# A change to a kernel

A Trainium2 kernel in Tile. Each change is traced through the code before it is run; then its result is given, and at the end why.

## The inputs

From the reference program:

~~~python
D_MODEL = 1024
BATCH = 1
SEQ = 1024
DEPTH = 2
DEC_BATCH = 8
DEC_SEQ = 1
PAST_LEN = 8192
PAGE_SIZE = 128
N_MIXERS = 2
N_CONV_LAYERS = (DEPTH + 1) // 2
N_RWKV_LAYERS = DEPTH // 2
N_META = 16
CONV_WIDTH = 31
CONV_BUF = CONV_WIDTH - 1
HEAD_SIZE = 64
N_HEADS = D_MODEL // HEAD_SIZE
D_FF = 4 * D_MODEL
DECAY_LORA = 64
AAA_LORA = 64
GATE_LORA = 128
RMS_EPS = 1e-6
LN_EPS = 1e-5
GN_EPS = 64e-5
L2_EPS = 1e-12
kernel_name = "hybrid_conformer_conv_rwkv7_step"
_drawn_inputs = setup_inputs
def setup_inputs(seed: int = 0) -> dict:
    key = jax.random.key(seed)
    ks = iter(jax.random.split(key, 64))
    D = D_MODEL
    NC = N_CONV_LAYERS
    NR = N_RWKV_LAYERS
    def nrm(shape, scale):
        return jax.random.normal(next(ks), shape, jnp.float32) * scale
    def uni(shape, lo, hi):
        return jax.random.uniform(next(ks), shape, jnp.float32, lo, hi)
    return {
        "x_prompt": nrm((BATCH, SEQ, D), 1.0),
        "x_sample": nrm((DEC_BATCH, DEC_SEQ, D), 1.0),
        "state_conv": nrm((NC, DEC_BATCH, CONV_BUF, D), 0.5),
        "state_shift": nrm((NR, DEC_BATCH, D), 1.0),
        "state_wkv": nrm((NR, DEC_BATCH, N_HEADS, HEAD_SIZE, HEAD_SIZE), 0.3),
        "meta_tokens": nrm((N_META, D), 1.0),
        "norm_mix": 1.0 + nrm((DEPTH, D), 0.05),
        "norm_mlp": 1.0 + nrm((DEPTH, D), 0.05),
        "norm_final": 1.0 + nrm((D,), 0.05),
        "conv_w_pw1": nrm((NC, D, 2 * D), D ** -0.5),
        "conv_b_pw1": nrm((NC, 2 * D), 0.02),
        "conv_w_dw": nrm((NC, CONV_WIDTH, D), CONV_WIDTH ** -0.5),
        "conv_b_dw": nrm((NC, D), 0.02),
        "conv_ln_g": 1.0 + nrm((NC, D), 0.05),
        "conv_ln_b": nrm((NC, D), 0.02),
        "conv_w_pw2": nrm((NC, D, D), D ** -0.5),
        "conv_b_pw2": nrm((NC, D), 0.02),
        "rwkv_x_mix": uni((NR, 6, D), 0.0, 1.0),
        "rwkv_w_r": nrm((NR, D, D), D ** -0.5),
        "rwkv_w_k": nrm((NR, D, D), D ** -0.5),
        "rwkv_w_v": nrm((NR, D, D), D ** -0.5),
        "rwkv_w_o": nrm((NR, D, D), D ** -0.5),
        "rwkv_w0": uni((NR, D), -3.0, 1.0),
        "rwkv_w1": nrm((NR, D, DECAY_LORA), 0.5 * D ** -0.5),
        "rwkv_w2": nrm((NR, DECAY_LORA, D), 0.5 * DECAY_LORA ** -0.5),
        "rwkv_a0": nrm((NR, D), 0.1),
        "rwkv_a1": nrm((NR, D, AAA_LORA), 0.5 * D ** -0.5),
        "rwkv_a2": nrm((NR, AAA_LORA, D), 0.5 * AAA_LORA ** -0.5),
        "rwkv_g1": nrm((NR, D, GATE_LORA), D ** -0.5),
        "rwkv_g2": nrm((NR, GATE_LORA, D), GATE_LORA ** -0.5),
        "rwkv_k_k": 0.85 + nrm((NR, D), 0.05),
        "rwkv_k_a": 1.0 + nrm((NR, D), 0.05),
        "rwkv_r_k": nrm((NR, N_HEADS, HEAD_SIZE), 0.1),
        "rwkv_gn_g": 1.0 + nrm((NR, D), 0.05),
        "rwkv_gn_b": nrm((NR, D), 0.02),
        "w_mlp_in": nrm((DEPTH, D, D_FF), D ** -0.5),
        "w_mlp_out": nrm((DEPTH, D_FF, D), D_FF ** -0.5),
    }
def setup_inputs(seed=0):
    import zlib
    import numpy as np
    out = dict(_drawn_inputs(seed))
    spreads = {}
    factors = {'conv_b_pw1': 2.681, 'conv_ln_b': 3.063, 'rwkv_gn_g': 3.55, 'rwkv_gn_b': 8.0}
    for name, (base, spread) in spreads.items():
        noise = np.random.default_rng([zlib.crc32(name.encode()), seed]).standard_normal(out[name].shape)
        drawn = base * np.exp(spread * noise) if base else spread * noise
        out[name] = __import__('jax').numpy.asarray(drawn.astype(out[name].dtype))
    for name, factor in factors.items():
        out[name] = (out[name] * factor).astype(out[name].dtype)
    return out
~~~

## The kernel

This version passes the check below. Parts that the changes do not touch are left out, as marked.

~~~python
# ... lines 1 to 5 stand in the diff
from concourse.masks import make_identity
F32 = mybir.dt.float32
F32R = mybir.dt.float32r
BF16 = mybir.dt.bfloat16
AF = mybir.ActivationFunctionType
ALU = mybir.AluOpType
AX = mybir.AxisListType
PSUM = bass.MemoryType.PSUM
P = 128
D = 1024
KT = D // P
DFF = 4096
META = 16
SEQ = 1024
DEC = 8
NP_TOK = META + SEQ
T = NP_TOK + DEC
CW = 31
CB = CW - 1
# ... lines 25 to 32 left out
G2 = [(16, 328), (344, 352), (696, 352)]
# ... lines 34 to 39 left out
def hybrid_step(tc, x_prompt, x_sample, state_conv, state_shift, state_wkv, meta_tokens,
# ... lines 41 to 49 left out
    ctx = ExitStack()
    with ctx:
        def pool(stack, name, bufs, **kw):
            return stack.enter_context(tc.tile_pool(name=name, bufs=bufs, reuse_waits="tile", **kw))
# ... lines 54 to 58 left out
        eps_t = consts.tile([P, 4], F32, name="eps_t")
# ... lines 60 to 103 left out
        def vec(name, i):
            c = col[name] + i
            return pvec[:, c:c + 1]
        cur = {}
        def open_tmp(stack, nmax, tag, bufs=3, stats=True, **kw):
            cur["n"] = cur["wide"] = nmax
            cur["tmp"] = pool(stack, f"tmp{tag}", bufs, **kw)
            if stats:
                cur["stat"] = pool(stack, f"stat{tag}", 1, **kw)
        def stat(name, tag, bufs, w=None):
            return cur["stat"].tile([P, w or cur["n"]], F32, name=name, tag=tag, bufs=bufs)
        def open_weights(stack, raw_bufs, bufs, tag):
            if raw_bufs:
                cur["raw"] = pool(stack, f"wraw{tag}", raw_bufs)
            cur["wsp"] = pool(stack, f"wsp{tag}", 1)
            cur["bufs"] = bufs
        kept_place = tc.keep_in_program_order
        def split(hi, lo, src, eng_lo):
            nc.scalar.copy(hi, src)
            return eng_lo.tensor_sub(lo, src, hi.bitcast(F32))
        def load_raw(src, shape, name):
            a, b = shape
            raw = cur["raw"].tile([P, 8 * P], F32, name=f"{name}_raw", tag="raw")
            nc.sync.dma_start(raw[:, :a * b].rearrange("p (a b) -> p a b", a=a), src)
            return raw
        def load_w(src, shape, name, eng_lo, tag="w", raw=None, keep=False):
# ... lines 130 to 138 stand in the diff
            step = 2 * P if eng_lo is nc.gpsimd else a * b
            for c in range(0, a * b, step):
                cs = slice(c, min(c + step, a * b))
                eng_lo.tensor_sub(lo[:, cs], raw[:, cs], hi[:, cs].bitcast(F32))
            v = lambda t: t[:, :a * b].rearrange("p (a b) -> p a b", a=a)
            return v(hi), v(lo)
        def col_src(w, m):
            return w[:, m * P:(m + 1) * P].rearrange("(k p) c -> p k c", p=P)
        def load_col(w, m, name, eng_lo, tag="w", keep=False):
            return load_w(col_src(w, m), (KT, P), name, eng_lo, tag, keep=keep)
        def blocks_of(raw):
            return raw.rearrange("p (a b) -> p a b", a=KT)
        def col_stream(cols, ahead):
            raws = {}
            for i in range(len(cols)):
                for j in range(i, min(i + ahead + 1, len(cols))):
                    if j not in raws:
                        raws[j] = load_raw(col_src(*cols[j][:2]), (KT, P), cols[j][2])
                yield blocks_of(raws.pop(i))
        def mm3(ps, w, act, first, last, onto=False):
# ... lines 159 to 165 stand in the diff
            ps = bank(f"ps_{name}")
            for k in range(KT):
                mm3(ps[:, :n], block_of(w, k), [tile_of(part, k)[:, :n] for part in act], k == 0, k == KT - 1)
                if fill and k == KT // 2 - 1:
                    fill()
            return ps
        def block_of(w, k):
            hi, lo = w[k // UK] if isinstance(w, list) else w
# ... lines 174 to 189 stand in the diff
            return [[pl.tile([P, nmax], F32R, name=f"{name}_{q}{k}", tag=f"act{q}{k}") for k in range(KT)] for q in "hl"]
        def new_act(pl, name, nmax, tag="act"):
            return (pl.tile([P, KT, nmax], F32R, name=f"{name}_h", tag=f"{tag}h"),
                    pl.tile([P, KT, nmax], F32R, name=f"{name}_l", tag=f"{tag}l"))
        def tt(name, tag):
            return cur["tmp"].tile([P, cur["n"]], F32, name=name, tag=tag)
        def mean_parts(src, n, name, square, tag="acc"):
            accs = []
            for i, eng in enumerate((nc.gpsimd, nc.vector)):
                acc = stat(f"acc_{name}{i}", f"{tag}{i}", 1)
                ks = range(i, KT, 2)
                for j, k in enumerate(ks):
                    if square:
                        d = tt(f"sq_{name}{k}", "t1") if j else acc
                        nc.scalar.activation(d[:, :n], src[:, k, :n], AF.Square)
                        d = d[:, :n]
                    else:
                        d = src[:, k, :n]
                    if j:
                        eng.tensor_add(acc[:, :n], acc[:, :n] if square or j > 1 else src[:, ks[0], :n], d)
                accs.append(acc)
            return accs
        def mean_bcast(accs, n, name):
            ps = bank(f"st_{name}", "x")
# ... lines 214 to 220 stand in the diff
                nc.scalar.activation(sq, src, AF.Square)
                i = k % len(engs)
                if k >= KT - 2:
                    out.append(sq)
                elif k < len(engs):
                    (out if own else first).append(sq)
# ... lines 227 to 233 stand in the diff
        def rstd_of(ps, n, eps_i, name, tag="rs", bufs=2):
            sd = stat(f"sd_{name}", "sd", 1)
            nc.scalar.activation(sd[:, :n], ps[:, :n], AF.Sqrt, bias=eps_t[:, eps_i:eps_i + 1])
            rs = stat(f"rs_{name}", tag, bufs)
            nc.vector.reciprocal(rs[:, :n], sd[:, :n])
            return rs
        def mlp_in(pl, hv, n, layer, name, sums):
            late = []
            def rs():
                if not late:
                    late.append(rstd_of(mean_bcast(sums, n, name), n, 0, name, "rsm", 2))
                return late[0]
            ah, al = (new_acts if layer else new_act)(pl, name, cur["wide"])
            if not layer:
                rs()
            for k in range(KT):
                g = vec("norm_mlp", layer * KT + k)
                hi, lo = tile_of(ah, k), tile_of(al, k)
                nc.scalar.activation(hi[:, :n], hv[:, k, :], AF.Copy, scale=g)
                nc.vector.scalar_tensor_tensor(lo[:, :n], hv[:, k, :], g, hi[:, :n].bitcast(F32),
                                               op0=ALU.mult, op1=ALU.subtract)
            return ah, al, rs
        def ranked(offset, gen):
            it = iter(gen)
            while True:
                with tc.high_priority(offset=offset):
                    try:
                        wait = next(it)
# ... lines 262 to 264 left out
        def filler(points, *streams):
            its = [(chain.from_iterable(gens), n) for gens, n in streams]
            seen = [0.0] * len(its)
            calls = [0]
            def fill():
                calls[0] += 1
                for i, (it, n) in enumerate(its):
                    while seen[i] < n * calls[0] / points:
                        seen[i] += next(it, n + 1)
            return fill, chain.from_iterable(it for it, _ in its)
        marks = {}
        MLP_POINTS = 6 * DFF // P
# ... lines 277 to 280 left out
        def mlp(layer, groups, lag, eng_w, eng_h, fill=None, done=None):
            w_in, w_out = w_mlp_in[layer], w_mlp_out[layer]
            nj = DFF // P
            hid = {}
# ... lines 285 to 291 left out
            def inp(j, w, group):
                gn, hv, n, ah, al, rs, hid_pool = group
                if j % 2 == 0:
                    hid[gn, j // 2] = [hid_pool.tile([P, 2, cur["wide"]], F32R, name=f"h{q}{layer}{gn}_{j}", tag=f"h{q}") for q in "hl"]
                hh, hl = hid[gn, j // 2]
# ... lines 297 to 303 left out
            def out(b, i, w, group):
                gn, hv, n, ah, al, rs, hid_pool = group
                hh, hl = hid[gn, b]
# ... lines 307 to 336 left out
            wo = list(load_out(nj // 2 - 1))
# ... lines 338 to 344 left out
        with ExitStack() as l0:
# ... lines 346 to 349 left out
            actp = [pool(l0, f"actp0{i}", 1) for i in range(2)]
# ... lines 351 to 362 left out
            def segments(g):
                c0, n = G0[g]
                out = []
                for c in range(0, n, P):
# ... lines 367 to 371 left out
                    lo, hi = max(a, META), min(b, NP_TOK)
# ... lines 373 to 395 left out
                st = cur["raw"].tile([P, D], F32, name=f"stg{i}", tag="raw")[:, :P]
# ... lines 397 to 406 left out
                wst = cur["raw"].tile([P, D], F32, name="wst", tag="raw")[:CW, :]
# ... lines 408 to 446 left out
            def pw1(g, act, fill, ready=()):
                n, npr = G0[g][1], prompt_of(g)
                ws = chain(ready, chain.from_iterable(pw1_weights(g, m) for m in range(len(ready) // 2, KT)))
# ... lines 450 to 464 left out
            def conv(g):
                n, ug = prompt_of(g), u[g]
                for pair in range(0, KT, 2):
                    ms = (pair, pair + 1)
                    acc = {m: psc.tile([P, 512], F32, name=f"cv{g}_{m}", tag="cv") for m in ms}
# ... lines 470 to 487 left out
            def conv_dec(c, c_col):
                sd = [decp.tile([P, D], F32, name=f"sdec{i}", tag="st", bufs=2)[:4 * CB, :] for i in range(2)]
# ... lines 490 to 525 left out
            MW = 6
# ... lines 527 to 529 left out
            def ln_silu(g):
# ... lines 531 to 550 left out
                rs = rstd_of(ps, n, 1, f"ln{g}")
# ... lines 552 to 568 left out
            def norm_out(g):
                c0, n = G0[g]
                hv = h[g][:, :, :n]
# ... lines 572 to 579 left out
                rs = mean_bcast(parts, n, f"d{g}")
                sd = stat(f"sd_d{g}", "sd", 1)
# ... lines 582 to 590 left out
            def post(g):
# ... lines 592 to 595 left out
                add, sums = square_sums(n, f"m0{g}", lambda k: u[g][:, k, :n], (nc.gpsimd, nc.vector), True)
                pw2(g, ln_act[g], add)
                hv = h[g][:, :, :n]
                ah, al, rs = mlp_in(actp[1], hv, n, 0, f"m0{g}", sums)
# ... lines 600 to 609 left out
                fill, rest = filler(MLP_POINTS, *streams)
# ... lines 611 to 614 left out
            with ExitStack() as s:
                TX = 32
                EARLY = 1
                xin = pool(s, "xin", 3)
                fill, rest = filler(8 * KT, ([ranked(CV0, conv(0)), ranked(CV0, ln_silu(0))], EARLY * (15 * KT // 2 + 2 + 2 * MW + KT)))
# ... lines 620 to 623 left out
                first = pw1_weights(0, 0)
# ... lines 625 to 651 left out
                own, prev = (xin.tile([P, D], F32, name=f"lr{s_}", tag="xt").rearrange("p (k c) -> p k c", k=KT) for s_ in "op")
# ... lines 653 to 676 left out
        def block_ind(w, name, view):
            nb = P // w
# ... lines 679 to 743 left out
        def second(parts, name):
            raw = lorap.tile([P, D], F32, name=name)
# ... lines 746 to 751 left out
        sst = cur["raw"].tile([P, D], F32, name="sst", tag="raw")
# ... lines 753 to 760 left out
            so = cur["raw"].tile([P, D], F32, name="so", tag="raw")
# ... lines 762 to 811 left out
        def proj(w, act, n, name, fill=None, at=(2, 5)):
# ... lines 813 to 818 left out
        sums = []
# ... lines 820 to 826 left out
                def add():
                    for j in range(4):
                        nc.tensor.matmul(pn[32 * j:32 * j + 32, :n // 4], head_sel(p), sq[:, n // 4 * j:n // 4 * (j + 1)],
                                         start=p == 0, stop=p == KT - 1, tile_position=(0, 32 * j))
# ... lines 831 to 856 left out
        def mixer_in(g, tick):
# ... lines 858 to 872 left out
            def narrow_w(name, srcs):
                out = []
                for q, src in enumerate(srcs):
                    raw = wide.tile([P, 4 * P], F32, name=nm(name, q) + "_raw", tag="wide")
# ... lines 877 to 923 left out
            def first():
# ... lines 925 to 1100 left out
                o = aside if aside is not None else wk.tile([P, 256], F32, name=f"tt{c}_{j}", tag="tt")[:B]
# ... lines 1102 to 1160 left out
        landed = set()
# ... lines 1162 to 1168 left out
        def chunk(c):
# ... lines 1170 to 1206 left out
            sw = w_([P, KT, HS], "sw", c)
# ... lines 1208 to 1240 left out
            fs = w_([P, KT, HS], "fs", c, "w1")
# ... lines 1242 to 1271 left out
        def invert():
            while invs:
                wait = next(invs[0], None)
# ... lines 1275 to 1326 left out
        def norm_gate():
# ... lines 1328 to 1362 left out
            for c in range(1, NCH, 2):
# ... lines 1364 to 1367 left out
                lo = META + (c - 1) * HS
                for hf in range(2):
                    rest = load_rest(hf, lo, P)
# ... lines 1371 to 1387 left out
            rest = load_rest(0, NP_TOK, DEC)
# ... lines 1389 to 1391 left out
            for hf in range(2):
                if hf:
                    rest = load_rest(hf, NP_TOK, DEC)
# ... lines 1395 to 1401 left out
        def norms_to(c):
            while st["normed"] < c:
                wait = next(ng, None)
# ... lines 1405 to 1407 left out
        def settle(c):
            while st["normed"] < c:
                advance(CHUNK_WAIT * NCH, c)
                next(ng)
        PACE = [0, 1.4, 1.3, 2.4]
        def tick(g, slow):
            invert()
            advance(PACE[g] * slow, NCH - 1)
            next(ng, None)
        in_order = lambda: tc.manual_schedule(engines={nc.tensor.engine})
        with in_order():
            shift_in()
            for _ in prepare(0):
                pass
            carry["keys"] = keys(0, lambda: None)
            for _ in range(KT + 1):
                next(carry["keys"])
            for g in range(4):
                mixer_in(g, lambda slow=1.0: tick(g, slow))
            for _ in range(4):
                tick(3, 1.0)
            carry["tail"]()
            invert()
            settle(-(-(sum(G2[0]) - META) // HS))
# ... lines 1432 to 1477 stand in the diff
                accs = mean_parts(hv, n, f"f{g}", True)
                yield 3
                for k in range(KT):
                    if k % 2:
                        nc.scalar.activation(hv[:, k, :], hv[:, k, :], AF.Copy, scale=vec("norm_final", k))
                    else:
                        nc.vector.tensor_scalar(hv[:, k, :], hv[:, k, :], vec("norm_final", k), None, op0=ALU.mult)
                    if k == 3:
                        yield 2
                starts = range(0, n, P)
                ps = bank(f"fs{g}", "x")
                for j, i in enumerate(starts):
                    w = min(P, n - i)
                    for q, acc in enumerate(accs):
                        nc.tensor.matmul(ps[:w, j:j + 1], acc[:, i:i + w], ones_d[:, 0:1], start=q == 0, stop=q == 1)
                ss = stat(f"os{g}", "os", 1, 4)
                whole = n // P
                for w, js in ((P, slice(0, whole)), (n % P, slice(whole, len(starts)))):
                    if js.stop > js.start:
                        nc.scalar.activation(ss[:w, js], ps[:w, js], AF.Sqrt, bias=eps_t[:w, 0:1])
                        nc.vector.reciprocal(ss[:w, js], ss[:w, js])
                yield 2
                for j, i in enumerate(starts):
                    w = min(P, n - i)
                    c = lo - META + i
                    np_ = max(0, min(w, SEQ - c))
                    ot = cur["raw"].tile([P, D], F32, name=f"ot{g}_{i}", tag="raw")
                    for hf in range(2):
                        pt = bank(f"pf{g}{i}{hf}", two if hf else "w" if two == "w" else "mm")
                        for q in range(4):
                            nc.tensor.transpose(pt[:w, q * P:(q + 1) * P], hv[:, hf * 4 + q, i:i + w], ident)
                        cs = slice(hf * 512, (hf + 1) * 512)
                        if hf:
                            nc.scalar.activation(ot[:w, cs], pt[:w, :], AF.Copy, scale=ss[:w, j:j + 1])
                        else:
                            nc.vector.tensor_scalar(ot[:w, cs], pt[:w, :], ss[:w, j:j + 1], None, op0=ALU.mult)
                    if np_:
                        nc.sync.dma_start(o_y_prompt[0, c:c + np_, :], ot[:np_, :])
                    if np_ < w:
                        nc.sync.dma_start(o_y_sample.rearrange("b t d -> (b t) d"), ot[np_:w, :])
                    yield 5
            def until(last):
                while st["done"] < last:
                    with tc.high_priority(offset=RE):
# ... lines 1522 to 1531 stand in the diff
                return (g, hv, n, *mlp_in(actp, hv, n, 1, f"m1{g}", sums), hidp)
            DL, DN, NL = 74, 96, 16
            wide, right = max(n for lo, n in G2[1:]), dict(side="right")
            def next_h():
                lw.close()
                residp2 = pool(l1, "resid2", 2, **right)
# ... lines 1538 to 1540 left out
            def late_start(n):
                for _ in range(n):
                    yield 1
            fill, rest = filler(2 * KT + MLP_POINTS,
                                ([until(NCH - 1), next_h()], FA * CHUNK_WAIT * (NCH - 1 - st["done"]) + INV),
                                ([late_start(DL), decode_step()], DL + DN), ([late_start(NL), norms_to(NCH)], NGA + NL))
            add, sums = sums_of(0)
            with in_order():
                load_h(0, residp, cur["wide"])
                mixer_out(0, actp, fill, add)
# ... lines 1551 to 1577 stand in the diff
                split(hi, lo, src, eng)
            def later_half(sums):
                norm1 = normed(1, sums)
                acts = new_acts(actp, "b2", wide)
                hi_lo["7"], hi_lo["3"] = ([t[i * UK:(i + 1) * UK] for t in acts] for i in range(2))
                for k in range(UK):
                    yield 1
                    norm1(k)
                    norm1(UK + k)
                    t3 = tt(f"t3_{k}", "t1")[:, :n]
                    nc.vector.tensor_sub(t3, f32_of[1][UK + k], f32_of[1][k])
# ... lines 1589 to 1600 stand in the diff
            def first_half(sums):
                norm2 = normed(2, sums)
                acts = new_acts(actp2, "b1", wide)
                hi_lo["1"], hi_lo["2"] = ([t[i * UK:(i + 1) * UK] for t in acts] for i in range(2))
                six = residp.tile([P, KT, wide], F32R, name="t2", tag="h")
                hi_lo["6"] = [[six[:, i * UK + k, :] for k in range(UK)] for i in range(2)]
                spare = [("ey", 3), ("eq", 1), ("ebv", 1), ("egt", 2)]
                five = [wn.tile([P, KT * HS], F32R, name=f"t1_{tag}{i}", tag=tag, bufs=b)[:, :n] for tag, b in spare for i in range(b)]
                five += [combp.tile([P, wide], F32R, name="t1_7")]
                four = [combp.tile([P, wide], F32R, name=f"t4_{i}") for i in range(KT)]
                hi_lo["5"], hi_lo["4"] = ([t[:UK], t[UK:]] for t in (five, four))
                a, b = f32_of[1], f32_of[2]
                for i in range(2):
                    for k in range(UK):
                        norm2(i * UK + k)
                        parted("12"[i], k, b[i * UK + k], nc.vector)
                for k in range(UK):
                    nc.vector.tensor_sub(a[k], a[k], b[k])
                    nc.vector.tensor_sub(a[UK + k], a[UK + k], a[k])
                    parted("6", k, a[UK + k], nc.vector)
                for k in range(UK):
                    nc.vector.tensor_sub(b[UK + k], b[UK + k], a[UK + k])
                    parted("4", k, b[UK + k], nc.gpsimd)
                for k in range(UK):
                    parted("5", k, a[k], nc.gpsimd)
# ... lines 1626 to 1637 stand in the diff
                    nc.vector.tensor_sub(s2, s1, a11)
                    nc.vector.tensor_sub(s4, a12, s2)
                    sums_w[s] = {"1": a11, "2": a12, "3": s4, "4": a22, "5": s1, "6": s2, "7": a21}
                return unit(sums_w[s][q], f"wi1_{s}_{q}")
            def evict(s, i, g, c):
                if (g, s) not in hid:
                    hid[g, s] = [HID[g].tile([P, 2, wide], F32R, name=f"h{q}1{g}_{s}", tag=f"h{q}") for q in "hl"]
# ... lines 1645 to 1688 stand in the diff
                    raws[s, u // 2] = load_raw(src, (2, 4 * P), f"wo1_{s}_{u // 2}").rearrange("p (a b) -> p a b", a=2)
                return unit(raws[s, u // 2][:, :, u % 2 * 2 * P:(u % 2 + 1) * 2 * P], f"wo1_{s}_{u}")
            def out(s, m, g, w):
                hh, hl_ = hid[g, s]
                ps = bank(f"out1_{s}_{g}_{m}")
                for j in range(2):
                    c = slice(m % 2 * P, (m % 2 + 1) * P)
                    mm3(ps[:, :n], [part[:, j, c] for part in w], (hh[:, j, :n], hl_[:, j, :n]), j == 0, j == 1)
                nc.vector.tensor_add(hl[g][:, m, :n], hl[g][:, m, :n], ps[:, :n])
            def outs(s):
                for u in range(KT // 2):
                    w = out_weight(s, u)
                    for g in G:
                        for m in (2 * u, 2 * u + 1):
                            out(s, m, g, w)
                            yield
            def take(it, count):
                for _ in range(count):
                    next(it, None)
# ... lines 1708 to 1730 stand in the diff
                s = NS - 1
                ws = []
                for q, o in zip(LAST, END):
                    if q == "3":
                        take(pend, 2 * KT)
# ... lines 1736 to 1742 stand in the diff
                fill, rest = filler(KT, ([final(G[0], "mm")], 24))
                for m in range(KT):
                    out(s, m, G[1], ws[m // 2])
                    fill()
            for it in (rest, final(G[1], "V")):
                for _ in it:
                    pass
_INS = ['x_prompt', 'x_sample', 'state_conv', 'state_shift', 'state_wkv', 'meta_tokens',
        'norm_mix', 'norm_mlp', 'norm_final', 'conv_w_pw1', 'conv_b_pw1', 'conv_w_dw', 'conv_b_dw',
        'conv_ln_g', 'conv_ln_b', 'conv_w_pw2', 'conv_b_pw2', 'rwkv_x_mix', 'rwkv_w_r', 'rwkv_w_k',
        'rwkv_w_v', 'rwkv_w_o', 'rwkv_w0', 'rwkv_w1', 'rwkv_w2', 'rwkv_a0', 'rwkv_a1', 'rwkv_a2',
# ... lines 1754 to 1758 left out
def kernel(**inputs):
    import numpy as _np
    import concourse.bacc as _bacc
    from concourse.bass_utils import run_bass_kernel_spmd as _run
    nc = _bacc.Bacc("TRN2", target_bir_lowering=False, num_devices=1)
    arrays, args = {}, []
    for name in _INS:
        a = _np.ascontiguousarray(inputs[name])
        arrays[f"in_{name}_dram"] = a
        args.append(nc.dram_tensor(f"in_{name}_dram", a.shape, mybir.dt.from_np(a.dtype), kind="ExternalInput").ap())
    for i, (shape, dtype) in enumerate(_OUTS):
        dt = mybir.dt.from_np(_np.dtype(dtype))
        args.append(nc.dram_tensor(f"out_{i}_dram", shape, dt, kind="ExternalOutput").ap())
# ... lines 1772 to 1775 left out
~~~

## The check

Each version is built for the chip and then run in the instruction-level simulator with its race detector on. The run must end, and the outputs must be finite and agree with the reference within bounds. A version can fail by a data race, a semaphore race, a deadlock, NaN or inf, wrong values, a read of memory that it has not written, or a refusal by the build. The simulator fills memory that was never written with NaN and refuses most reads of bytes that still belong to an earlier tile. Tile gives a tile its slot at its first write; tiles of one tag take their slots in the order in which the code first writes them, while other ready work may be reordered; a deadlock over slots is found when the kernel is built.

## Change 1, to the kernel above

~~~diff
--- before.py
+++ after.py
@@ -1,5 +1,5 @@
 from contextlib import ExitStack, nullcontext
-from itertools import chain
+from itertools import chain, cycle
 import concourse.bass as bass
 import concourse.tile as tile
 from concourse import mybir
@@ -130,9 +130,12 @@
             a, b = shape
             if raw is None:
                 raw = load_raw(src, shape, name)
-            nb = cur["bufs"][tag]
-            hi = cur["wsp"].tile([P, 8 * P], F32R, name=f"{name}_hi", tag=tag + "h", bufs=nb)
-            lo = cur["wsp"].tile([P, 8 * P], F32R, name=f"{name}_lo", tag=tag + "l", bufs=nb)
+            if "slot" in cur:
+                hi, lo = cur["slot"](name)
+            else:
+                nb = cur["bufs"][tag]
+                hi = cur["wsp"].tile([P, 8 * P], F32R, name=f"{name}_hi", tag=tag + "h", bufs=nb)
+                lo = cur["wsp"].tile([P, 8 * P], F32R, name=f"{name}_lo", tag=tag + "l", bufs=nb)
             cast = nc.scalar.copy(hi[:, :a * b], raw[:, :a * b])
             if keep:
                 kept_place(cast)
@@ -159,7 +162,7 @@
             nc.tensor.matmul(ps, w[0], act[0], start=first, stop=False, skip_group_check=onto)
             nc.tensor.matmul(ps, w[1], act[0], start=False, stop=False, skip_group_check=onto)
             nc.tensor.matmul(ps, w[0], act[1], start=False, stop=last, skip_group_check=onto)
-        UK, UB = KT // 2, 8
+        UK = KT // 2
         def bank(name, tag="mm"):
             return cur[tag].tile([P, 512], F32, name=name, tag=tag)
         def dense(w, act, n, name, fill=None):
@@ -174,16 +177,18 @@
             k = k % UK if isinstance(w, list) else k
             return hi[:, k, :], lo[:, k, :]
         def unit(src, name, keep=False):
-            hi, lo = (cur["units"].tile([P, UK, P], F32R, name=f"{name}_{q}", tag="u" + q, bufs=UB) for q in "hl")
+            if not cur.get("pair"):
+                cur["pair"] = [t[:, i * UK * P:(i + 1) * UK * P] for t in cur["slot"](name) for i in range(2)]
+            hi, lo = cur["pair"].pop(0), cur["pair"].pop(len(cur["pair"]) // 2)
             a, b = src.shape[1:]
-            hv, lv = (t.rearrange("p k c -> p (k c)").rearrange("p (a b) -> p a b", a=a) for t in (hi, lo))
+            hv, lv = (t.rearrange("p (a b) -> p a b", a=a) for t in (hi, lo))
             cast = nc.scalar.copy(hv, src)
             if keep:
                 kept_place(cast)
             step = 2 * P // b
             for i in range(0, a, step):
                 nc.gpsimd.tensor_sub(lv[:, i:i + step], src[:, i:i + step], hv[:, i:i + step].bitcast(F32))
-            return (hi, lo) if b == P else (hv, lv)
+            return hv, lv
         def tile_of(act, k):
             return act[k] if isinstance(act, list) else act[:, k]
         def new_acts(pl, name, nmax):
@@ -214,7 +219,7 @@
             for i, acc in enumerate(accs):
                 nc.tensor.matmul(ps[:, :n], ones_d, acc[:, :n], start=i == 0, stop=i == len(accs) - 1)
             return ps
-        def square_sums(n, name, place, engs, own=False):
+        def square_sums(n, name, place, engs, own=False, tag=None):
             out, first = [], []
             def add(k, src):
                 sq = place(k)
@@ -227,7 +232,7 @@
                 else:
                     a = b = out[i][:, :n] if i < len(out) else None
                     if a is None:
-                        out.append(stat(f"acc_{name}{i}", f"acc{i}", 1))
+                        out.append(stat(f"acc_{name}{i}", *(tag or (f"acc{i}", 1))))
                         a, b = out[i][:, :n], first[i]
                     engs[i].tensor_add(a, b, sq)
             return add, out
@@ -1432,46 +1437,55 @@
         ld.close()
         with ExitStack() as l1:
             open_tmp(l1, N2, "2", 3, False)
+            rings = [pool(l1, f"wsp{i}", 1) for i in "fs"]
             actp = pool(l1, "actp1", 1)
             cur["stat"] = pool(l1, "stat2", 1)
             residp = pool(l1, "resid1", 1)
             hidp = pool(l1, "hidp1", 2)
-            lf = ctx.enter_context(ExitStack())
-            open_weights(lf, 0, {"w": 5}, "f")
+            cur["ring"], cur["turn"] = (0, 0, 0, 0, 1), 0
+            def slot(name):
+                i = cur["ring"][cur["turn"] % len(cur["ring"])]
+                cur["turn"] += 1
+                return [rings[i].tile([P, 8 * P], F32R, name=f"{name}_{q}", tag="w" + q, bufs=(4, 1)[i]) for q in ("hi", "lo")]
+            cur["slot"] = slot
             hl = {}
             NGA, FA, FB, INV = 180, 1.5, 40, 24
             def load_h(g, residp, wide):
                 lo, n = G2[g]
                 hl[g] = residp.tile([P, KT, wide], F32, name=f"h1_{g}", tag="h")
                 nc.sync.dma_start(hl[g][:, :, :n], d_h[:, :, lo:lo + n])
-            def mixer_out(g, actp, fill, add):
+            def load_z(g, actp, after=lambda: None):
                 lo, n = G2[g]
-                h1 = hl[g]
-                def block(m):
-                    if not g:
-                        return load_col(rwkv_w_o[0], m, f"wo{g}_{m}", nc.gpsimd, keep=m > 0)
-                    raw = blocks_of(load_raw(col_src(rwkv_w_o[0], m), (KT, P), f"wo{g}_{m}"))
-                    return [unit(raw[:, i * UK:(i + 1) * UK], f"wo{g}_{m}_{i}", m > 0) for i in range(2)]
                 z = new_acts(actp, f"z{g}", cur["wide"])
-                ws, per = [], 8 * P // n
+                per = 8 * P // n
                 for p in range(0, KT, per):
                     t = cur["raw"].tile([P, 8 * P], F32, name=f"zr{g}{p}", tag="raw")
                     some = min(per, KT - p)
                     v = t[:, :some * n].rearrange("p (k t) -> p k t", k=some)
                     nc.sync.dma_start(v, d_z[:, p:p + some, lo:lo + n])
                     if p == 0:
-                        ws.append(block(0))
+                        after()
                     for i in range(some):
                         low = split(z[0][p + i][:, :n], z[1][p + i][:, :n], v[:, i], nc.vector)
                 scans.setdefault(4, low.ins)
-                ws.append(block(1))
+                return z
+            def wo_block(m, name):
+                return load_col(rwkv_w_o[0], m, f"wo{name}_{m}", nc.gpsimd, keep=m > 0)
+            def wo_product(g, m, w, z, fill, add):
+                n = G2[g][1]
+                h1 = hl[g]
+                ps = dense(w, z, n, f"oo{g}_{m}", fill)
+                nc.vector.tensor_add(h1[:, m, :n], h1[:, m, :n], ps[:, :n])
+                add(m, h1[:, m, :n])
+                fill()
+            def mixer_out(g, actp, fill, add):
+                ws = []
+                z = load_z(g, actp, lambda: ws.append(wo_block(0, g)))
+                ws.append(wo_block(1, g))
                 for m in range(KT):
                     if m + 2 < KT:
-                        ws.append(block(m + 2))
-                    ps = dense(ws.pop(0), z, n, f"oo{g}_{m}", fill)
-                    nc.vector.tensor_add(h1[:, m, :n], h1[:, m, :n], ps[:, :n])
-                    add(m, h1[:, m, :n])
-                    fill()
+                        ws.append(wo_block(m + 2, g))
+                    wo_product(g, m, ws.pop(0), z, fill, add)
             def final(g, two="w"):
                 lo, n = G2[g]
                 hv = hl[g][:, :, :n]
@@ -1522,10 +1536,10 @@
                         invert()
                         wait = next(rec)
                     yield (next(ng, None) or 1) if wait is None else wait
-            def sums_of(g):
+            def sums_of(g, tag=None):
                 n = G2[g][1]
                 return square_sums(n, f"m1{g}", lambda k: cur["tmp"].tile([P, cur["n"]], F32, name=f"sq{g}_{k}", tag="t2")[:, :n],
-                                   (nc.gpsimd, nc.vector))
+                                   (nc.gpsimd, nc.vector), tag=tag)
             def group(g, actp, hidp, sums):
                 n = G2[g][1]
                 hv = hl[g][:, :, :n]
@@ -1551,27 +1565,21 @@
                 mlp(1, [group(0, actp, hidp, sums)], 2, nc.gpsimd, nc.vector, fill)
                 for _ in rest:
                     pass
-            lf.close()
             cur["wide"] = wide
-            cur["units"] = pool(l1, "units", UB)
-            mixed_w = pool(l1, "mixw", 5)
             actp2, hidp2 = pool(l1, "actp2", 1, **right), pool(l1, "hidp2", 2, **right)
-            fill, rest = filler(2 * KT, ([final(0)], FB))
-            add, sums = sums_of(1)
-            with in_order():
-                mixer_out(1, actp, fill, add)
-            with in_order():
-                for _ in rest:
-                    pass
             combp = pool(l1, "combp", 1)
+            cur["turn"] = 0
             G, HID = (2, 1), {1: hidp, 2: hidp2}
             n = wide
             f32_of, hi_lo = {}, {}
             def normed(g, sums):
-                rs = rstd_of(mean_bcast(sums, n, f"m1{g}"), n, 0, f"m1{g}", "rsm", 2)
+                ps = mean_bcast(sums, n, f"m1{g}")
+                rs = stat(f"sd_m1{g}", "sd", 1)
+                nc.scalar.activation(rs[:, :n], ps[:, :n], AF.Sqrt, bias=eps_t[:, 0:1])
+                nc.vector.reciprocal(ps[:, :n], rs[:, :n])
                 tiles = [HID[g].tile([P, 2, wide], F32, name=f"nf{g}_{i}", tag="h" + "hl"[i % 2]) for i in range(KT // 2)]
                 f32_of[g] = [tiles[k // 2][:, k % 2, :n] for k in range(KT)]
-                return lambda k: nc.vector.scalar_tensor_tensor(f32_of[g][k], hl[g][:, k, :n], vec("norm_mlp", KT + k), rs[:, :n],
+                return lambda k: nc.vector.scalar_tensor_tensor(f32_of[g][k], hl[g][:, k, :n], vec("norm_mlp", KT + k), ps[:, :n],
                                                                 op0=ALU.mult, op1=ALU.mult)
             def parted(q, k, src, eng):
                 hi, lo = (t[k] for t in hi_lo[q])
@@ -1589,12 +1597,33 @@
                     parted("7", k, t3, nc.vector)
                     yield 1
                     parted("3", k, f32_of[1][UK + k], nc.vector)
-            fill, rest = filler(2 * KT, ([late_start(2), later_half(sums)], 2 + 2 * UK + 2))
-            add, sums = sums_of(2)
+            LEAD = 3
+            adds = {}
+            fill, rest = filler(3 * KT, ([late_start(4), final(0)], FB + 4))
+            fills = {1: fill, 2: fill}
             with in_order():
-                mixer_out(2, actp2, fill, add)
+                for g in (1, 2):
+                    adds[g] = sums_of(g, ("rsm", 2) if g == 2 else None)
+                ws = {}
+                zs = {1: load_z(1, actp, lambda: ws.update({0: wo_block(0, "")}))}
+                for m in (1, 2):
+                    ws[m] = wo_block(m, "")
+                for m in range(KT + LEAD):
+                    if m < KT:
+                        if m + 3 < KT:
+                            ws[m + 3] = wo_block(m + 3, "")
+                        wo_product(1, m, ws[m], zs[1], fills[1], adds[1][0])
+                    if m == 0:
+                        zs[2] = load_z(2, actp2)
+                    if m == KT - 1:
+                        for _ in rest:
+                            pass
+                        fills[2], rest = filler(2 * LEAD + 2, ([late_start(1), later_half(adds[1][1])], 2 * UK + 1))
+                    if m >= LEAD:
+                        wo_product(2, m - LEAD, ws.pop(m - LEAD), zs[2], fills[2], adds[2][0])
                 for _ in rest:
                     pass
+            sums = adds[2][1]
             lps.close()
             for tag, bufs in (("mm", 3), ("x", 1), ("V", 2), ("Z", 1), ("X", 1)):
                 cur[tag] = pool(l1, f"pair{tag}", bufs, space=PSUM)
@@ -1626,12 +1655,15 @@
             w_in, w_out = w_mlp_in[1], w_mlp_out[1]
             NS = DFF // (2 * P)
             raws, sums_w, hid, held = {}, {}, {}, {}
+            spare = [rings[1].tile([P, 8 * P], F32, name=f"sw{q}", tag="w" + q)[:, i * UK * P:(i + 1) * UK * P] for q in ("hi", "lo") for i in range(2)]
+            spare.append(combp.tile([P, UK * P], F32, name="sw"))
+            mixed = cycle([t.rearrange("p (k c) -> p k c", k=UK) for t in spare])
             def weight(s, q):
                 if s not in raws:
                     raws[s] = [blocks_of(load_raw(col_src(w_in, 2 * s + i), (KT, P), f"wi1_{2 * s + i}")) for i in range(2)]
                     (a11, a12), (a21, a22) = ((r[:, :UK], r[:, UK:]) for r in raws[s])
                     order = (4, 1, 2) if s == 0 else (1, 2, 4)
-                    made = {i: mixed_w.tile([P, UK, P], F32, name=f"s{i}_{s}", tag="s") for i in order}
+                    made = {i: next(mixed) for i in order}
                     s1, s2, s4 = (made[i] for i in (1, 2, 4))
                     nc.vector.tensor_add(s1, a21, a22)
                     nc.vector.tensor_sub(a21, a11, a21)
@@ -1645,44 +1677,48 @@
                 hh, hl_ = hid[g, s]
                 split(hh[:, i, :n], hl_[:, i, :n], c, nc.vector)
             def squared(c):
-                nc.vector.scalar_tensor_tensor(c, c, 0.0, c, op0=ALU.max, op1=ALU.mult)
-            def snap(name, ps, tag=None, bufs=1):
-                t = (stat(name, tag, bufs) if tag else tt(name, "t2"))[:, :n]
+                nc.scalar.activation(c, c, AF.Relu)
+                nc.scalar.activation(c, c, AF.Square)
+            def snap(name, ps, tags=None):
+                t = (stat(name, *tags) if tags else tt(name, "t2"))[:, :n]
                 nc.scalar.copy(t, ps)
                 return t
-            def product(s, q, early=False):
-                w = weight(s, q)
-                tag = "Y" if early and q == "3" else {"2": "X", "7": "Z", "4": "Z"}.get(q, "V")
+            def landed(s, q, early):
+                ps = held[s, bank_of(q, early)]
+                if q in "17" or early and q == "3":
+                    tags = {"7": (f"acc{s}", 1), "3": ("rsm", 2)}.get(q) if early else None
+                    held[s, {"1": "m1", "7": "z1", "3": "y3"}[q]] = snap(f"s{q}_{s}", ps, tags)
+                    return
+                if q == "6":
+                    held[s, "u2"] = snap(f"s{q}_{s}", ps)
+                    return
+                g, i = {"2": (0, 0), "4": (0, 1), "5": (1, 1), "3": (1, 0)}[q]
+                if q == "3":
+                    squared(ps)
+                    evict(s, i, G[g], ps)
+                    return
+                c = tt(f"c{s}_{q}", "t1")[:, :n] if q == "5" else ps
+                nc.vector.tensor_add(c, ps, held.pop((s, {"2": "m1", "4": "u2", "5": "z1"}[q])))
+                squared(c)
+                evict(s, i, G[g], c)
+                if (s, "y3") in held and q == "5":
+                    nc.vector.tensor_add(ps, ps, held.pop((s, "y3")))
+                    squared(ps)
+                    evict(s, 0, G[1], ps)
+            def bank_of(q, early):
+                return "Y" if early and q == "3" else {"2": "X", "7": "Z", "4": "Z"}.get(q, "V")
+            def product(q, *sets, early=False):
+                ws = [weight(s, q) for s in sets]
+                tag = bank_of(q, early)
                 first = tag == "Y" or q in "127"
                 if first:
-                    held[s, tag] = bank(f"{tag}{s}", "mm" if tag == "Y" or early and s and tag == "Z" else tag)[:, :n]
-                ps = held[s, tag]
+                    for s in sets:
+                        held[s, tag] = bank(f"{tag}{s}", "mm" if tag == "Y" or early and s and tag != "V" else tag)[:, :n]
                 for k in range(UK):
-                    mm3(ps, block_of([w], k), [t[k][:, :n] for t in hi_lo[q]], first and k == 0, k == UK - 1, not first)
-                c = lambda: tt(f"c{s}_{q}", "t1")[:, :n]
-                if tag == "Y":
-                    held[s, "y3"] = snap(f"y3_{s}", ps, f"acc{s}")
-                elif q == "1":
-                    held[s, "m1"] = snap(f"m1_{s}", ps)
-                elif q == "7":
-                    held[s, "z1"] = snap(f"z1_{s}", ps, *(("sd", 1) if s else ("rsm", 2)) if early else ())
-                elif q == "6":
-                    held[s, "u2"] = snap(f"u2_{s}", ps)
-                if q in "245":
-                    t = c()
-                    nc.vector.tensor_add(t, ps, held.pop((s, {"2": "m1", "4": "u2", "5": "z1"}[q])))
-                    squared(t)
-                    evict(s, *{"2": (0, G[0]), "4": (1, G[0]), "5": (1, G[1])}[q], t)
-                if q == "3" and not early:
-                    t = c()
-                    nc.scalar.activation(t, ps, AF.Relu)
-                    nc.scalar.activation(t, t, AF.Square)
-                    evict(s, 0, G[1], t)
-                if q == "5" and (s, "y3") in held:
-                    t = held.pop((s, "y3"))
-                    nc.vector.tensor_add(t, ps, t)
-                    squared(t)
-                    evict(s, 0, G[1], t)
+                    for s, w in zip(sets, ws):
+                        mm3(held[s, tag], block_of([w], k), [t[k][:, :n] for t in hi_lo[q]], first and k == 0, k == UK - 1, not first)
+                for s in sets:
+                    landed(s, q, early)
             def out_weight(s, u):
                 if (s, u // 2) not in raws:
                     src = w_out[2 * s * P:(2 * s + 2) * P, u * 2 * P:(u + 2) * 2 * P].rearrange("(j p) c -> p j c", p=P)
@@ -1708,23 +1744,18 @@
             ORDER, LAST = "1762543", "1276453"
             MID, END = (0, 2, 3, 3, 3, 3, 2), (0, 0, 2, 4, 5, 5, 0)
             with in_order():
-                product(0, "7", True)
+                product("7", 0, 1, early=True)
                 first_half(sums)
-                product(0, "3", True)
-                for q in "73":
-                    product(1, q, True)
-                for s in range(2):
-                    for q in "12":
-                        product(s, q, True)
-                for q in "645":
-                    for s in range(2):
-                        product(s, q)
+                for q in "3126":
+                    product(q, 0, 1, early=True)
+                for q in "45":
+                    product(q, 0, 1)
                 pend = outs(0)
                 take(pend, 2 * KT)
                 pend = outs(1)
                 for s in range(2, NS - 1):
                     for q, o in zip(ORDER, MID):
-                        product(s, q)
+                        product(q, s)
                         take(pend, o)
                     take(pend, 2 * KT)
                     pend = outs(s)
@@ -1736,7 +1767,7 @@
                         ws = [out_weight(s, u) for u in range(KT // 2)]
                         for m in range(5):
                             out(s, m, G[0], ws[m // 2])
-                    product(s, q)
+                    product(q, s)
                     take(pend, o)
                 for m in range(5, KT):
                     out(s, m, G[0], ws[m // 2])
~~~

### Trace

1. The hunks, in order.
- Import of `cycle`.
- `load_w`: takes `hi, lo` from `cur["slot"]` when it is set.
- `UB` removed.
- `unit`: halves of a ring slot pair, via `cur["pair"]`.
- `square_sums`: optional tag for the accumulators.
- `l1` set-up: pools `wspf` (4 slots per tag) and `wsps` (1 slot), tags `whi`/`wlo`, ring (0,0,0,0,1); `mixer_out` split up.
- `sums_of`: passes the tag.
- Pools `units`, `mixw` removed; `turn` reset; `normed` keeps the reciprocal in PSUM tag `x`.
- Groups 1 and 2 share W_o blocks, group 2 lagging by 3.
- `spare`/`mixed`: five F32 halves, four under the `wsps` tags, cycled.
- `squared` on ScalarE; `landed` works in place in PSUM; `product` takes several sets.
- The two call-site hunks.

2. `unit` pairing. `pair` starts as [hi0, hi1, lo0, lo1]. `pop(0)` gives hi0; 3 remain, `pop(1)` gives lo0. The next call gets hi1, then `pop(0)` of [lo1]. With b = 128, hv is [P,4,128], the old shape. The pairing is right.

3. W_o blocks. `turn` is 0, so blocks 0..7 use rings 0,0,0,0,1,0,0,0. At trip m, block m+3 is traced before group 2 reads block m-3. Ring 0 has four slots: blocks 0..3 fill them, block 4 takes ring 1, block 5 (traced at m=2) needs block 0's slot, freed by `wo_product(2, 0)` at m=3. Is there a cycle? TensorE first needs block 5 at m=5. The cast on ScalarE is kept in place (`keep=m > 0`), so ScalarE may stall there until group 2's product 0 ends.

4. What that product needs. It needs `zs[2]`, split at m=0, before the cast of block 5; TensorE runs group 1's products 2 and 3 ahead of it, with blocks 2 and 3 cast earlier. Their banks are freed by the VectorE `tensor_add`, which does not depend on the Square in `add`. The fills carry `final(0)`: four late steps, then `mean_parts` on ScalarE. `seen` must reach 44·calls/24. Calls 1 and 2 (m=0) consume the four late steps only as far as 3.67, so four steps. Call 3 (m=1) needs 5.5: `mean_parts`, seen 7. Call 4 needs 7.33: scaling, seen 9. Call 5 (m=2, after block 5's cast) needs 9.17: the `fs` matmuls on `accs` already squared, then Sqrt on ScalarE, seen 11.

5. The transposes of `final(0)`. Call 6 needs 11, met. Call 7 (m=3, mid group 1) needs 12.83: the first output tile, eight transposes on TensorE ahead of group 2's product 0. They read odd k = 5, 7 of `hv`, scaled by `nc.scalar.activation(hv[:, k, :], ...)`. The code after `yield 2` at k == 3 runs in call 5, so k = 5 and 7 are traced after the cast of block 5. If ScalarE holds traced order there, the chain is: cast 5 waits for group 2's product 0, which follows the transposes on TensorE, which wait for the k = 5 scaling, which follows cast 5.

6. Recount of step 4. `dense` calls `fill` once (at `k == KT // 2 - 1`) and `wo_product` once, so two calls per product; m=0 gives calls 1, 2, m=1 calls 3, 4, m=2 calls 5, 6, m=3 calls 7, 8 then group 2. The filler has 24 points against 16 + 8 calls (group 2 at m = 3..6), consistent. The count stands. What `tc.keep_in_program_order` binds is not printed, and the Trainium skill does not say. Only TensorE is in `manual_schedule`; other ready ScalarE work may be reordered, so the scaling can pass a cast with no slot unless the kept place bars it. The cycle is possible, not shown.

7. Ring 1 in the last MLP. `spare` is declared under `whi`/`wlo` with default bufs 1, agreeing with `(4, 1)[1]`. These two tiles are written through `mixed` for every s up to 15, so they hold ring 1's only slots to the end. `cur["ring"]` is set once as (0,0,0,0,1); no printed line changes it. After eight W_o blocks `turn` is 8.

8. Turns of `unit` pairs. `product("7", 0, 1)`: `weight(0)` writes `s1` and onward into `spare`, pair at turn 8, ring[3] = 0, holding 7/0 and 7/1. `product("3", 0, 1)`: turn 9, ring[4] = 1. This declares `wi1_0_3_hi` under `whi` in `rings[1]`, whose single slot belongs to `swhi`.

9. Was `swhi` written first? For s=0 the order is (4,1,2): s4 = swhi half 0, s1 = swhi half 1, s2 = swlo half 0. `tensor_add(s1, a21, a22)` writes `swhi` inside the first `weight` call, before the turn-9 cast. Same-tag tiles are first written in code order, so `swhi` takes the slot. The turn-9 cast reads `sums_w[0]["3"]` = s4, which is `swhi` half 0 itself: `nc.scalar.copy(hv, src)` needs the slot released, and release needs this same read done, plus all later writes for s = 2..15. The instruction waits on itself through the slot. `unit` is not called earlier, so no leftover pair shifts the count; any fifth pair would hit ring 1 anyway. The lines in this region (1626 to 1637, 1645 to 1688, 1708 to 1730) appear in the diff without any ring assignment. The cycle is certain.

10. Remaining places. `reciprocal(ps, rs)` writes fp32 to PSUM, legal; `scalar_tensor_tensor` has one PSUM tensor input. `tensor_add(c, ps, held...)` in place has one PSUM input; the Trainium skill, "PSUM — Partial Sum Buffer", allows one per VectorE instruction. For q=2 and 4 the banks X and Z end their use there, and q=5 keeps V intact through `c` for q=3. `split` from PSUM reads on ScalarE and VectorE; Tile serializes same-bank pairs. Early banks: Z1, Y0, Y1, X1 on `mm` with 3 slots, each snapped promptly; V0 and V1 take two slots. `mixed` with five halves: s=1 takes swlo1, sw, swhi0 for (1,2,4), overwriting set 0's s4 during `product("7")`, before "3" reads it: wrong values in set 0, were the build to finish.

11. Ranking. The slot cycle of step 9 holds on every schedule and is found at build time, ahead of the overwritten s4 of step 10. The possible cycle of step 5 would be of the same kind. A space refusal cannot be summed from the printed lines. The forecast is a deadlock over ring 1's slot.

Verdict before the run: it deadlocks (chance of passing: 3 in 100).

### Result

The version deadlocked.

~~~text
DeadlockException: Deadlock detected!
Tile wo1_0_1_raw_25383 (needed by I-25384, InstDMACopy from kernel.py::127) is waiting for a slot of tag 'raw' of pool 'wrawd' (bufs=5); all of that tag's slots are held by wi1_0_raw_24890, wi1_1_raw_24892, wi1_2_raw_24903, wi1_3_raw_24905, wo1_0_0_raw_25309.
Tile swlo_24886 (needed by I-24907, InstTensorTensor from kernel.py::1668) is waiting for a slot of tag 'wlo' of pool 'wsps' (bufs=1); all of that tag's slots are held by swlo_24885.
Tile swhi_24883 (needed by I-24897, InstTensorTensor from kernel.py::1671) is waiting for a slot of tag 'whi' of pool 'wsps' (bufs=1); all of that tag's slots are held by swhi_24884.
Tile wi1_0_4_hi_25209 (needed by I-25211, InstTensorCopy from kernel.py::185) is waiting for a slot of tag 'whi' of pool 'wspf' (bufs=4); all of that tag's slots are held by wi1_0_1_hi_25087, wi1_0_2_hi_25125, wi1_0_6_hi_25173, wi1_0_7_hi_24898.
If the tiles on a line above must be live at the same time, raise bufs= for their tag or give some of them another tag.
  line 1803, in kernel: with tile.TileContext(nc, schedule_with_timeline_sim=True) as tc:
~~~

## Trying a fix

The message has `swhi_24883` waiting for `swhi_24884` and `swlo_24886` for `swlo_24885`, each with bufs=1. In the added `spare` line the call `rings[1].tile(...)` stands inside both loops, so it makes four tiles, two per tag, and keeps half of each. Set 0 writes `s1` in 24884 first and needs it until product "5", but `s4` wants 24883 before product "3". A repair can make one tile per tag and cut it twice. Two slips remain behind it: step 9's turn 9 puts `wi1_0_3` in `wsps`, so the ring must leave out ring 1 once `spare` owns it; and step 10's five halves let set 1's `s4` overwrite set 0's. Writing `s4` only when "3" is asked for cures that without a sixth half.

~~~diff
--- before.py
+++ after.py
@@ -1656,5 +1656,7 @@
             NS = DFF // (2 * P)
             raws, sums_w, hid, held = {}, {}, {}, {}
-            spare = [rings[1].tile([P, 8 * P], F32, name=f"sw{q}", tag="w" + q)[:, i * UK * P:(i + 1) * UK * P] for q in ("hi", "lo") for i in range(2)]
+            cur["ring"] = (0,)
+            whole_sw = [rings[1].tile([P, 8 * P], F32, name=f"sw{q}", tag="w" + q) for q in ("hi", "lo")]
+            spare = [t[:, i * UK * P:(i + 1) * UK * P] for t in whole_sw for i in range(2)]
             spare.append(combp.tile([P, UK * P], F32, name="sw"))
             mixed = cycle([t.rearrange("p (k c) -> p k c", k=UK) for t in spare])
@@ -1669,6 +1671,7 @@
                     nc.vector.tensor_sub(a21, a11, a21)
                     nc.vector.tensor_sub(s2, s1, a11)
-                    nc.vector.tensor_sub(s4, a12, s2)
                     sums_w[s] = {"1": a11, "2": a12, "3": s4, "4": a22, "5": s1, "6": s2, "7": a21}
+                if q == "3":
+                    nc.vector.tensor_sub(sums_w[s]["3"], sums_w[s]["2"], sums_w[s]["6"])
                 return unit(sums_w[s][q], f"wi1_{s}_{q}")
             def evict(s, i, g, c):
~~~

Each `wsps` tag now has one tile, and the units rotate through the four `wspf` slots, eight halves as before. Set 0's `s4` is cast before set 1's is written over it, while `a12` and `s2` stay intact. No bytes are added. The first raw block of a set lives until "3", at most four or five raw tiles by count. The left-out lines and faults hidden by the early deadlock are the remaining risk, and a moderate one. Chance of passing: 80 in 100.

The patched version passed the check.

The run confirms the three mends together, not any one alone; the patched version was not run on a chip. The patch cures the fault. The shared W_o blocks, the two-set products and the PSUM work stay. It gives up ring 1 as a slot for units in the last MLP. From set 2 on, where "3" is the last product, it also needs a set's first `raw` block and `s2` until "3" has been asked for. In sets 0 and 1 "3" comes before "1", "2" and "6", which read the same block and `s2`, so there the block lives until "2" and not, as said before the run, until "3".

## Why change 1 failed

Each `tile` call makes a tile of its own, and a tag with one slot admits a second tile only after the last use of the first, wherever that use stands in later sets. A view reused through `cycle` keeps one tile but holds only its newest value, so every reader of the old value must come first in the code. Before the change, `mixw` supplied a fresh tile per sum from five slots, and `units` had a pool apart.

On a chip. The build stops while the instructions are being ordered, so no program exists and nothing reaches a chip.

The trace in hindsight. The trace reached its forecast through a second cycle on the same slot, not the one the message names. Steps 8 and 9 decided it. Turn 9 does fall on `rings[1]`, in keeping with `wspf` holding only 7, 1, 2 and 6; that cycle alone is not run.

Step 7, "These two tiles": four are declared. Step 9, "s4, which is `swhi` half 0 itself": s4 is swhi_24883, a separate tile from the holder swhi_24884, and it is blocked at its own first write, before the cast. The cast therefore does not wait on its own read of the holder, as step 9 says and step 11 relies on; it waits for s4 and for a slot whose holder is written again in later sets.

Steps 5 and 6 rested on the unprinted `keep_in_program_order`. That cycle did not form: the patched version leaves those lines as they were and passes. Step 10's overwritten s4 follows from the code and was not run alone; the patched version writes set 1's s4 after set 0's "3" is cast. Step 10, "each snapped promptly": X1 is not snapped but summed, squared and evicted in place, and Z1 keeps its `mm` slot until product "4".

To carry over. When a comprehension both calls `tile` and slices the result, count the `tile` calls over all its loops and compare the tiles live at once per tag with that tag's bufs. When long-lived tiles take over a ring's tag, check that the ring no longer hands that tag out. When views are cycled by hand, check that each value's last reader comes before the next write to its view.
